# A change to a kernel

A Trainium2 kernel in raw Bass. Each change is traced through the code before it is run; then its result is given, and at the end why.

## The inputs

From the reference program:

~~~python
D_MODEL = 1024
BATCH = 1
SEQ = 256
DEPTH = 2
N_EVEN = (DEPTH + 1) // 2
N_ODD = DEPTH // 2
NORM_EPS = 1e-6
SSD_HEAD_DIM = 64
SSD_HEADS = 16
SSD_GROUPS = 2
SSD_HEADS_PER_GROUP = SSD_HEADS // SSD_GROUPS
SSD_STATE = 128
SSD_CHUNK = 128
CONV_WIDTH = 4
D_SSM = SSD_HEADS * SSD_HEAD_DIM
CONV_DIM = D_SSM + 2 * SSD_GROUPS * SSD_STATE
GLA_HEADS = 4
GLA_KEY_DIM = D_MODEL // 2
GLA_VAL_DIM = D_MODEL
GLA_HEAD_K = GLA_KEY_DIM // GLA_HEADS
GLA_HEAD_V = GLA_VAL_DIM // GLA_HEADS
GLA_GATE_RANK = 16
GLA_GATE_NORM = 16.0
GLA_CHUNK = 64
IN_SIZES = (D_SSM, CONV_DIM, SSD_HEADS, GLA_KEY_DIM, GLA_KEY_DIM, GLA_VAL_DIM, GLA_VAL_DIM, GLA_GATE_RANK)
IN_COLS = sum(IN_SIZES)
MIX_WIDTH = D_SSM + GLA_VAL_DIM
MLA_HEADS = 16
MLA_NOPE = 64
MLA_ROPE = 32
MLA_V = 64
MLA_Q_RANK = 384
MLA_KV_RANK = 256
ROPE_THETA = 10000.0
ATTN_BLOCK = 128
FFN_HIDDEN = -(-(8 * D_MODEL) // (3 * 256)) * 256
N_RET_HEADS = 4
RET_HEAD_DIM = 128
RET_WIDTH = N_RET_HEADS * RET_HEAD_DIM
def setup_inputs(seed=0):
    out = dict(first_inputs(seed))
    for name, value in second_inputs(seed + 1).items():
        if name != "x":
            out[name + "_2"] = value
    return out
def setup_inputs(seed=0):
    import zlib
    import numpy as np
    out = dict(_drawn_inputs(seed))
    spreads = {}
    factors = {'ssd_norm': 3.811,
     'gla_gk_b': 2.731,
     'gla_norm': 6.016,
     'mix_norm_odd': 8.0,
     'q_lora_norm': 8.0,
     'kv_lora_norm': 8.0,
     'q_nope_norm': 8.0,
     'q_rope_norm': 8.0,
     'k_nope_norm': 8.0,
     'k_rope_norm': 8.0,
     'ffn_norm': 2.72,
     'ret_norm_g_2': 31.237,
     'pool_scale_2': 22.693,
     'conv_b_pw1_2': 31.591,
     'conv_b_dw_2': 46.308,
     'conv_ln_g_2': 108.736,
     'conv_ln_b_2': 200.0,
     'conv_b_pw2_2': 200.0,
     'mixer_norm_g_2': 2.877,
     'ffn_norm_g_2': 8.0}
    for name, (base, spread) in spreads.items():
        noise = np.random.default_rng([zlib.crc32(name.encode()), seed]).standard_normal(out[name].shape)
        drawn = base * np.exp(spread * noise) if base else spread * noise
        out[name] = jnp.asarray(drawn.astype(out[name].dtype))
    for name, factor in factors.items():
        out[name] = (out[name] * factor).astype(out[name].dtype)
    return out
~~~

## The kernel

This version passes the check below. Parts that the changes do not touch are left out, as marked.

~~~python
from contextlib import ExitStack
import numpy as np
import concourse.bass as bass
from concourse import mybir
F32 = mybir.dt.float32
F32R = mybir.dt.float32r
I32 = mybir.dt.int32
U32 = mybir.dt.uint32
ALU = mybir.AluOpType
ACT = mybir.ActivationFunctionType
AX = mybir.AxisListType.X
P = 128
EPS = 1e-6
NR = 3
NH = 3
CH = 2048
# ... lines 17 to 19 left out
for _name, _n in (("mix_norm_even", 8), ("conv_w", 48), ("conv_b", 12), ("ssd_norm", 8), ("gk_b", 4),
# ... lines 21 to 90 left out
    def at(self, name):
        return self.value.get(name, (None, 0))
# ... lines 93 to 100 left out
class Ring:
# ... lines 102 to 107 left out
    def take(self, name, bank=None, keep=False):
# ... lines 109 to 116 left out
        if keep:
            self.kept.add(bank)
# ... lines 119 to 121 left out
        self.arena, self.at = arena, 0
# ... lines 123 to 133 left out
def f32(ap):
    return ap.bitcast(F32)
class SsdTiles:
    def __init__(self, arena):
        room = Room(arena)
        self.xbc = room(12 * 259, 12)
# ... lines 140 to 144 left out
        self.S = room(1536, 2, 3)
# ... lines 146 to 154 left out
        self.acc = cut(arena[:, a:a + 3072], 12)
# ... lines 156 to 225 left out
def build(nc, d_x, d_ws, d_cols, d_c0, d_c1, d_c2, d_gkw2, d_poolw, d_rows, d_pos, d_out):
    ctx = ExitStack()
    with ctx:
        def sb(name, shape, dt=F32):
            return ctx.enter_context(nc.sbuf_tensor(name, shape, dt))
        raw = sb("raw", [P, NR, CH])
        whi = sb("whi", [P, NH, CH], F32R)
        wlo = sb("wlo", [P, NH, CH], F32R)
# ... lines 234 to 239 left out
        arena = sb("arena", [P, 24700])
        banks = [ctx.enter_context(nc.psum_tensor(f"pb{i}", [P, 512], F32)) for i in range(8)]
        keys = [f"{e}.{s}" for e in ("pe", "act", "dve", "pool") for s in STAGES]
        keys += ["act.hi", "dve.lo"] + [f"sp.raw{i}" for i in range(NR)] + [f"sp.{n}" for n in LOADS] + ["sp.out"]
        tally = Tally({k: ctx.enter_context(nc.semaphore("s_" + k.replace(".", "_"))) for k in keys})
        sig, at, last = tally.sig, tally.at, tally.last
# ... lines 246 to 258 left out
        def col(name, i=0, n=1, parts=P):
            a = COLS[name][0] + i
            return cols[0:parts, a:a + n]
# ... lines 262 to 271 left out
        def sp_program(e):
# ... lines 273 to 275 left out
            for n in (1, 0, 2):
                e.dma_start(raw[:, n, 0:width(n)], d_ws[n, :, 0:width(n)]).then_inc(*sig(f"sp.raw{n}", f"raw{n}", by=16))
# ... lines 278 to 281 left out
            for n in range(3, len(PLAN)):
# ... lines 283 to 296 left out
                e.wait_ge(*at(f"lo{n - NR}"))
                if n == 4:
                    e.wait_ge(*at("lo1.b"))
                e.dma_start(raw[:, n % NR, 0:width(n)], d_ws[n, :, 0:width(n)]).then_inc(
                    *sig(f"sp.raw{n % NR}", f"raw{n}", by=16))
# ... lines 302 to 306 left out
        def pe_program(e):
# ... lines 308 to 313 left out
            def weights(n):
                e.wait_ge(*at(f"lo{n}"))
                w, k = width(n), PLAN[n][2]
                return cut(whi[:, n % NH, 0:w], k), cut(wlo[:, n % NH, 0:w], k)
# ... lines 318 to 396 left out
            def ssd_stage():
# ... lines 398 to 406 left out
                def turn_xs(t, c):
                    b = claim(f"xs{t}{c}")
                    e.wait_ge(*at("conv2"))
                    for i in range(4):
                        m = tr(b[:, 128 * i:128 * i + 128], T.xbc[:, 4 * c + i, 3 + 128 * t:131 + 128 * t])
                    m.then_inc(*sig(key, f"xsT{t}{c}"))
                def decays(n):
                    c, g, hh = SSD_UNITS[n]
                    if hh == 0:
                        b = claim(f"cb{c}{g}")
                        cs = slice(3 + 128 * c, 131 + 128 * c)
                        e.matmul(b[:, 0:128], T.xbc[:, 8 + g, cs], T.xbc[:, 10 + g, cs], start=True,
# ... lines 419 to 426 left out
                def outputs(n):
# ... lines 428 to 446 left out
                    else:
                        b = claim(f"off{g}")
                        e.wait_ge(*at("pv1"))
                        e.matmul(b[:, :], T.xbc[:, 10 + g, 131:259], T.pv[:, g, :], start=True,
# ... lines 451 to 514 left out
                for i in range(4):
# ... lines 516 to 519 left out
                    if i == 3:
# ... lines 521 to 523 left out
                        for g in range(2):
                            m = tr(b[:, 128 * g:128 * g + 128], T.xbc[:, 8 + g, 3:131])
# ... lines 526 to 776 left out
            def conf_stage():
# ... lines 778 to 780 left out
                tap = [0]
                def taps(ft):
                    b = claim(f"tp{ft}", keep=True)
                    e.wait_ge(*at(f"up{ft}"))
                    for w in range(31 - ON_PE[ft], 31):
                        e.wait_ge(*at(f"dg{tap[0]}"))
                        m = e.matmul(b[:, 0:256], T.diag[:, tap[0] % NG, :], T.up[:, ft, w:w + 256],
                                     start=w == 31 - ON_PE[ft], stop=w == 30)
                        m.then_inc(*sig(key, f"tap{tap[0]}", *([f"tpm{ft}"] if w == 30 else [])))
                        tap[0] += 1
# ... lines 791 to 814 left out
                            ft = 2 * j + i
                            m = tr(b[:, 256 * i + 128 * t:256 * i + 128 * t + 128], T.dn[:, t, 128 * ft:128 * ft + 128])
                    m.then_inc(*sig(key, f"ctm{j}"))
                bs = open_out(6)
                ring.over = (0, 1, 2, 3)
                turn(0)
                for j in range(4):
                    if j < 3:
                        turn(j + 1)
                    rows_out(key, 6, CHUNK["pw2", j], bs, (2 * j, 2 * j + 1), (f"clo{2 * j}", f"clo{2 * j + 1}"),
                             j == 0, j == 3)
            ssd_stage()
            ffn_stage(0)
            mla_stage()
            ffn_stage(1)
            ret_stage()
            ffn_stage(2)
            conf_stage()
            ffn_stage(3)
        def act_program(e):
            def hi(n):
                if n >= len(PLAN):
                    return
                e.wait_ge(*at(f"raw{n}"))
                if n >= NH:
                    e.wait_ge(*at(f"done{n - NH}"))
                e.activation(whi[:, n % NH, 0:width(n)], raw[:, n % NR, 0:width(n)], ACT.Copy).then_inc(
                    *sig("act.hi", f"hi{n}"))
            def run(key, name, out, a, func, **kw):
                e.activation(out, a, func, **kw).then_inc(*sig(key, *([name] if name else [])))
            def own():
                e.wait_ge(*last("act"))
            def squares(key, s, t, c, spot):
                e.wait_ge(*at(xname(s, t, c)))
                i = 2 * t + c
                run(key, f"sq{s}.{t}{c}", banks[spot][:, :], xt[:, t, half(c)], ACT.Square, accum_out=st[:, i:i + 1])
                if s:
                    tally.value[f"out{s - 1}.{t}{c}.gone"] = at(f"sq{s}.{t}{c}")
            def fill_x(key, s, gname, g0):
                for i in range(4):
                    e.wait_ge(*at(f"xT{s}.{i}"))
                    for j in range(2):
                        k = 2 * i + j
                        run(key, f"xhi{s}.{k}", ahi[:, k, :], bank(f"xT{s}.{i}")[:, 256 * j:256 * j + 256], ACT.Copy,
                            scale=col(gname, g0 + k))
            def fill(key, turned, slots, names, gains, free=None):
                e.wait_ge(*at(turned))
                if free is not None:
                    e.wait_ge(*at(f"done{free}"))
                for j, slot in enumerate(slots):
                    kw = {} if gains[j] is None else {"scale": gains[j]}
                    run(key, names[j], ahi[:, slot, :], bank(turned)[:, 256 * j:256 * j + 256], ACT.Copy, **kw)
            def ssd_stage():
                key, T = "act.ssd", ssd
                for t in range(2):
                    for c in range(2):
                        squares(key, 0, t, c, 2 * t + c)
                for t in range(2):
                    e.wait_ge(*at(f"r0.{t}"))
                    run(key, f"ssd.xn{t}0", T.zs[:, t, 0:512], xt[:, t, 0:512], ACT.Copy, scale=st[:, 4 + t:5 + t])
                e.wait_ge(*at("in.cols"))
                fill_x(key, 0, "mix_norm_even", 0)
                hi(0)
                hi(2)
                def exps(n):
                    e.wait_ge(*at(f"d{n}"))
                    run(key, f"e{n}", T.M[:, n % 3, :], T.M[:, n % 3, :], ACT.Exp)
                def pv_copy(g):
                    e.wait_ge(*at(f"pvm{g}"))
                    run(key, f"pv{g}", T.pv[:, g, :], bank(f"pv{g}")[:, :], ACT.Copy)
                    tally.value[f"pv{g}.gone"] = at(f"pv{g}")
                def head_squares(h):
                    e.wait_ge(*at(f"o{h}"))
                    for t in range(2):
                        i = 12 + 2 * h + t
                        if h or t:
                            own()
                        run(key, f"osq{h}", T.X[:, 0:256], bank(f"o{h}")[:, 256 * t:256 * t + 256], ACT.Square,
                            accum_out=st[:, i:i + 1])
                for j in range(6):
                    hi(3 + j)
                    b = bank(f"cv{j}")
                    e.wait_ge(*at(f"cv{j}"))
                    if j == 0:
                        e.wait_ge(*at("zpad"))
                    run(key, None, T.xbc[:, 2 * j:2 * j + 2, 3:259], cut(b[:, :], 2), ACT.Copy)
                    for i in range(2):
                        ft = 2 * j + i
                        run(key, f"acc{ft}", T.acc[:, ft, :], b[:, 256 * i:256 * i + 256], ACT.Identity,
                            scale=col("conv_w", 36 + ft), bias=col("conv_b", ft))
                    tally.value[f"cv{j}.gone"] = at(f"acc{2 * j + 1}")
                    if j == 1:
                        e.wait_ge(*at("nabs"))
                        run(key, "u", T.u, T.nabs, ACT.Exp)
                        run(key, "ea", T.ea[:, 0:16], col("a_log", 0, 16), ACT.Exp)
                    if j == 2:
                        e.wait_ge(*at("w1"))
                        run(key, "lw", T.lw, T.w1, ACT.Ln)
                        e.wait_ge(*at("gk"))
                        for h in range(4):
                            run(key, f"X{h}", T.X[:, 256 * h:256 * h + 256],
                                bank(f"gk{h // 2}")[:, 256 * (h % 2):256 * (h % 2) + 256], ACT.Identity,
                                bias=col("gk_b", h))
                        tally.value["gk0.gone"], tally.value["gk1.gone"] = at("X1"), at("X3")
                    if j == 4:
                        e.wait_ge(*at("U0"))
                        run(key, "U1", T.U, T.U, ACT.Exp)
                    if j == 5:
                        e.wait_ge(*at("acol"))
                        run(key, "eac", T.eac, T.acol, ACT.Exp)
                        e.wait_ge(*at("U2"))
                        run(key, "U3", T.U, T.U, ACT.Ln)
                for i, dst in enumerate((T.k, T.k, T.q, T.q)):
                    hi(9 + i)
                    e.wait_ge(*at(f"kq{i}"))
                    run(key, f"kq{i}.gone", dst[:, half(i % 2)], bank(f"kq{i}")[:, :], ACT.Copy)
                    if i < 2:
                        e.wait_ge(*at("conv"))
                        for j in ((0,), (1, 2))[i]:
                            run(key, f"conv{j}", T.xbc[:, 4 * j:4 * j + 4, 3:259], T.acc[:, 4 * j:4 * j + 4, :],
                                ACT.Silu)
                    else:
                        for c in range(2):
# ... lines 938 to 944 left out
                for c in range(2):
                    hi(13 + 2 * c)
# ... lines 947 to 954 left out
                    hi(14 + 2 * c)
# ... lines 956 to 962 left out
                for c in range(4):
                    hi(17 + 2 * c)
# ... lines 965 to 975 left out
                    hi(18 + 2 * c)
# ... lines 977 to 988 left out
                def turn(j):
                    slots = [(8 + 2 * j) % 12, (9 + 2 * j) % 12]
                    gains = [col("gla_norm", i) if j < 4 else col("ssd_norm", 2 * (j - 4) + i) for i in range(2)]
# ... lines 992 to 1000 left out
                for j in range(8):
                    hi(CHUNK["w_out", 0] + j + 2)
# ... lines 1003 to 1009 left out
            def ffn_stage(f):
# ... lines 1011 to 1017 left out
                for j in range(12):
                    if j < 11:
                        hi(CHUNK[f"gate{f}", j] + 2)
# ... lines 1021 to 1030 left out
                        hi(CHUNK[f"up{f}", j] + 2)
# ... lines 1032 to 1040 left out
                    if j:
                        hi(CHUNK[f"down{f}", j - 1] + 2)
                for c in range(2):
                    squares(key, s + 1, 0, c, 4 + c)
            def mla_stage():
# ... lines 1046 to 1049 left out
                hi(n0 + 2)
                hi(n0 + 3)
# ... lines 1052 to 1058 left out
                hi(n0 + 4)
# ... lines 1060 to 1068 left out
                fill(key, "cqT.0", [8, 9], ["cqhi0", "cqhi1"], [col("q_lora", 0), col("q_lora", 1)])
                fill(key, "cqT.1", [10], ["cqhi2"], [col("q_lora", 2)])
                for bi, (kind, h0, nh, d, o0) in enumerate(MLA_BLOCKS):
                    if kind == "q":
                        hi(CHUNK["w_uq", bi] + 2)
                    elif bi in (3, 5):
                        hi(CHUNK["w_ukv", (bi - 3) // 2] + 2)
# ... lines 1076 to 1090 left out
                    if bi == 0:
                        fill(key, "kvT.0", [11, 0], ["kvhi0", "kvhi1"], [col("kv_lora", 0), col("kv_lora", 1)])
                    if bi == 4:
                        root(key, 9)
                def turn_heads(hp):
                    e.wait_ge(*at(f"qT{hp}"))
                    run(key, f"qh{hp}", T.qT[0:96, 2 * hp:2 * hp + 2, :], cut(bank(f"qt{hp}")[0:96, :], 2), ACT.Copy,
                        scale=col("qfull", 0, 1, 96))
# ... lines 1099 to 1129 left out
                for j in range(4):
                    if j < 3:
                        turn(j + 1)
                    hi(CHUNK["w_o", j] + 2)
# ... lines 1134 to 1140 left out
            def ret_stage():
# ... lines 1142 to 1144 left out
                for i, dst in enumerate((T.q, T.k, T.v, T.g, T.u)):
                    n = CHUNK["ret_w_in", 2 * i]
                    hi(n + 2)
# ... lines 1148 to 1155 left out
                    hi(n + 3)
# ... lines 1157 to 1180 left out
                for i in range(4):
                    e.wait_ge(*at(f"pwm{i}"))
                    run(key, f"phi{i}", ahi[:, 4 + i, :], bank(f"pw{i}")[:, 0:256], ACT.Copy, scale=col("pool_scale", i))
                for j in range(2):
                    hi(CHUNK["mix_w_out", j] + 2)
                for j in range(2):
                    fill(key, f"roT.{j}", [2 * j, 2 * j + 1], [f"rhi{2 * j}", f"rhi{2 * j + 1}"],
                         [col("ret_norm", 2 * j), col("ret_norm", 2 * j + 1)])
                for j in range(2):
                    hi(CHUNK["mix_w_out", 2 + j] + 2)
                for c in range(2):
                    squares(key, 5, 0, c, 4 + c)
            def conf_stage():
# ... lines 1194 to 1199 left out
                tap = [0]
                def diagonals(ft):
                    for w in range(31 - ON_PE[ft], 31):
                        if tap[0] >= NG:
                            e.wait_ge(*at(f"tap{tap[0] - NG}"))
                        run(key, f"dg{tap[0]}", T.diag[:, tap[0] % NG, :], ident, ACT.Copy, scale=col("w_dw", 8 * w + ft))
                        tap[0] += 1
                for p in range(10):
                    if p < 8:
                        hi(CHUNK["pw1", p] + 2)
                    if p >= 2:
                        diagonals(p - 2)
                    if p < 8 and p % 2:
                        e.wait_ge(*at(f"p1m{p}"))
                        for i in range(2):
# ... lines 1215 to 1217 left out
                            run(key, f"sg{ft}", T.sg[:, i, :], bank(f"p1.{p}")[:, 256 * i:256 * i + 256], ACT.Sigmoid,
                                bias=col("b_pw1", 8 + ft))
                        tally.value[f"p1.{p}.gone"] = at(f"sg{p}")
                        for i in range(2):
                            ft = p - 1 + i
                            e.wait_ge(*at(f"up{ft}"))
                            run(key, f"tap0.{ft}", T.cv[:, ft, :], T.up[:, ft, 0:256], ACT.Identity, scale=col("w_dw", ft),
                                bias=col("b_dw", ft))
                def turn(j):
                    e.wait_ge(*at(f"ctm{j}"))
                    for i in range(2):
                        ft = 2 * j + i
                        run(key, f"cz{ft}", T.cv[:, ft, :], bank(f"ct{j}")[:, 256 * i:256 * i + 256], ACT.Silu,
                            scale=col("ln_g", ft), bias=col("ln_b", ft))
# ... lines 1232 to 1235 left out
                for j in range(4):
                    if j < 3:
                        turn(j + 1)
                    hi(CHUNK["pw2", j] + 2)
# ... lines 1240 to 1250 left out
        def dve_program(e):
            def own():
                e.wait_ge(*last("dve"))
            def lo(n):
                if n >= len(PLAN):
                    return
                e.wait_ge(*at(f"hi{n}"))
                e.tensor_tensor(wlo[:, n % NH, 0:width(n)], raw[:, n % NR, 0:width(n)], f32(whi[:, n % NH, 0:width(n)]),
                                ALU.subtract).then_inc(*sig("dve.lo", f"lo{n}"))
            def tt(key, names, out, a, b, op):
                e.tensor_tensor(out, a, b, op).then_inc(*sig(key, *names))
            def ts(key, names, out, a, s1, op0, s2=None, op1=None):
                if op1 is None:
                    e.tensor_scalar(out, a, s1, None, op0).then_inc(*sig(key, *names))
                else:
                    e.tensor_scalar(out, a, s1, s2, op0, op1).then_inc(*sig(key, *names))
            def stt(key, names, out, a, s, b, op0, op1):
                e.scalar_tensor_tensor(out=out, in0=a, scalar=s, in1=b, op0=op0, op1=op1).then_inc(*sig(key, *names))
            def copy(key, names, out, a):
                e.tensor_copy(out, a).then_inc(*sig(key, *names))
            def recip(key, names, a):
                e.reciprocal(a, a).then_inc(*sig(key, *names))
            def sum_squares(key, s, t):
                e.wait_ge(*at(f"sq{s}.{t}1"))
                tt(key, [f"ss{s}.{t}"], st[:, 4 + t:5 + t], st[:, 2 * t:2 * t + 1], st[:, 2 * t + 1:2 * t + 2], ALU.add)
            def fill_x(key, s, gname, g0):
                for k in range(8):
                    i, j = k // 2, k % 2
                    e.wait_ge(*at(f"xhi{s}.{2 * i + 1}"))
                    stt(key, [f"xlo{s}.{k}"] + ([f"xT{s}.{i}.gone"] if j else []), alo[:, k, :],
                        bank(f"xT{s}.{i}")[:, 256 * j:256 * j + 256], col(gname, g0 + k), f32(ahi[:, k, :]), ALU.mult,
                        ALU.subtract)
            def fill(key, turned, slots, his, los, gains):
                for j, slot in enumerate(slots):
                    names = [los[j]] + ([turned + ".gone"] if j == len(slots) - 1 else [])
                    src = bank(turned)[:, 256 * j:256 * j + 256]
                    e.wait_ge(*at(his[-1]))
                    if gains[j] is None:
                        tt(key, names, alo[:, slot, :], src, f32(ahi[:, slot, :]), ALU.subtract)
                    else:
                        stt(key, names, alo[:, slot, :], src, gains[j], f32(ahi[:, slot, :]), ALU.mult, ALU.subtract)
            def residual(key, s, t):
                for c in range(2):
                    e.wait_ge(*at(f"sum{s}.{t}{c}"))
                    v = xt[:, t, half(c)]
                    tt(key, [f"x{s + 1}.{t}{c}"], v, v, bank(f"out{s}.{t}{c}")[:, :], ALU.add)
            def ssd_stage():
                key, T = "dve.ssd", ssd
                for t in range(2):
                    sum_squares(key, 0, t)
                for t in range(2):
                    e.wait_ge(*at(f"r0.{t}"))
                    ts(key, [f"ssd.xn{t}1"], T.zs[:, t, 512:1024], xt[:, t, 512:1024], st[:, 4 + t:5 + t], ALU.mult)
                e.wait_ge(*at("raw1"))
                copy(key, ["hi1"], whi[:, 1, :], raw[:, 1, :])
                own()
                e.tensor_tensor(wlo[:, 1, 0:1024], raw[:, 1, 0:1024], f32(whi[:, 1, 0:1024]), ALU.subtract).then_inc(
                    *sig("dve.lo", "lo1"))
                e.wait_ge(*at("in.cols"))
                fill_x(key, 0, "mix_norm_even", 0)
                lo(0)
                lo(2)
# ... lines 1313 to 1325 stand in the diff
                    if n >= 3:
                        e.wait_ge(*at(f"y{n - 3}"))
                    own()
                    for i in range(4):
                        h = 16 * c + 8 * g + 4 * hh + i
                        ts(key, [f"d{n}", f"dec{n}.gone"], T.M[:, n % 3, 128 * i:128 * i + 128],
                           bank(f"dec{n}")[:, 128 * i:128 * i + 128], T.acol[:, h:h + 1], ALU.subtract, 0.0, ALU.min)
                def masked(n):
                    c, g, hh = SSD_UNITS[n]
                    m = T.M[:, n % 3, :]
                    if hh == 0:
                        e.wait_ge(*at(f"cb{c}{g}"))
                        own()
                        tt(key, [f"cb{c}{g}.gone"], T.cb4, bank(f"cb{c}{g}")[:, 0:128], UM, ALU.mult)
                    e.wait_ge(*at(f"e{n}"))
                    own()
                    if c == 0:
                        w = slice(512 * g + 256 * hh, 512 * g + 256 * hh + 256)
                        tt(key, [], cut(T.xdte[:, w], 4), cut(T.xdt[:, 0, w], 4),
                           cut(m, 4)[:, :, 127:128].to_broadcast([P, 4, 64]), ALU.mult)
                        own()
                    tt(key, [f"masked{n}"], cut(m, 4), cut(m, 4), bc(T.cb4, [P, 4, 128], 1), ALU.mult)
                def add_y(c, g):
                    gsl = half(g)
                    if c == 1:
                        tmp = T.xdte[:, gsl]
                        e.wait_ge(*at(f"off{g}"))
                        e.wait_ge(*at("eac"))
                        tt(key, [f"off{g}.gone"], cut(tmp, 8), cut(bank(f"off{g}")[:, :], 8),
                           bc(T.eac[:, 16 + 8 * g:24 + 8 * g], [P, 8, 64], 2), ALU.mult)
                        own()
                        tt(key, [], T.xs[:, 1, gsl], T.xs[:, 1, gsl], tmp, ALU.add)
                    e.wait_ge(*at(f"y{4 * c + 2 * g + 1}"))
                    own()
                    tt(key, [f"Y{c}{g}", f"Y{c}{g}.gone"], T.xs[:, c, gsl], T.xs[:, c, gsl], bank(f"Y{c}{g}")[:, :],
                       ALU.add)
                def states(h):
                    s_ = T.S[:, h % 2]
                    e.wait_ge(*at(f"st{h}"))
                    if h >= 2:
                        e.wait_ge(*at(f"o{h - 2}"))
                    own()
                    copy(key, [], s_[:, 0, :], bank(f"stA{h}")[:, 0:256])
                    own()
                    stt(key, [f"stB{h}.gone"], s_[:, 1, :], s_[:, 0, :], T.dec[:, 4 * h + 1:4 * h + 2],
                        bank(f"stB{h}")[:, 0:256], ALU.mult, ALU.add)
                    own()
                    stt(key, [f"S{h}", f"stA{h}.gone"], s_[:, 2, :], s_[:, 1, :], T.dec[:, 4 * h + 2:4 * h + 3],
                        bank(f"stA{h}")[:, 256:512], ALU.mult, ALU.add)
                def head(h):
                    vs = slice(256 * h, 256 * h + 256)
                    e.wait_ge(*at(f"rh{h}"))
                    e.wait_ge(*at("gz1.1.gone"))
                    for t in range(2):
                        i = 12 + 2 * h + t
                        stt(key, [f"yg{h}", f"o{h}.gone"], T.gs[:, t, vs], bank(f"o{h}")[:, 256 * t:256 * t + 256],
# ... lines 1382 to 1389 stand in the diff
                            tt(key, ["glT.gone"], T.dtr[:, 16 * t:16 * t + 16], bank("glT")[:, 32 * t + 16:32 * t + 32],
                               col("dt_bias", 0, 16), ALU.add)
                        own()
                        stt(key, ["nabs"], T.nabs, T.dtr, -1.0, T.dtr, ALU.mult, ALU.min)
                    if j == 1:
                        e.wait_ge(*at("u"))
                        ts(key, ["w1"], T.w1, T.u, 1.0, ALU.add)
                        own()
                        ts(key, [], T.dm, T.w1, 1.0, ALU.subtract)
                        own()
                        ts(key, [], T.e0, T.dm, 0.0, ALU.is_equal)
                        own()
                        tt(key, [], T.dm, T.dm, T.e0, ALU.add)
                        own()
                        recip(key, [], T.dm)
                    if j == 2:
                        e.wait_ge(*at("lw"))
                        own()
                        tt(key, [], T.lw, T.lw, T.e0, ALU.add)
                        own()
                        tt(key, [], T.lw, T.lw, T.u, ALU.mult)
                        own()
                        tt(key, [], T.lw, T.lw, T.dm, ALU.mult)
                        own()
                        stt(key, [], T.dt, T.dtr, 0.0, T.lw, ALU.max, ALU.add)
                        e.wait_ge(*at("ea"))
                        own()
                        stt(key, ["a"], cut(T.a, 2), cut(T.dt, 2), -1.0, bc(T.ea[:, 0:16], [P, 2, 16], 1), ALU.mult,
                            ALU.mult)
                    if j == 3:
                        e.wait_ge(*at("X3"))
                        stt(key, ["U0"], T.U, T.X, -1.0, T.X, ALU.mult, ALU.min)
                    if j == 4:
                        e.wait_ge(*at("acolm"))
                        copy(key, ["acol", "acol.gone"], T.acol, bank("acol")[:, 0:32])
                        own()
                        ts(key, [], T.X, T.X, 0.0, ALU.min)
                        e.wait_ge(*at("U1"))
                        ts(key, ["U2"], T.U, T.U, 1.0, ALU.add)
                    if j == 5:
                        e.wait_ge(*at("U3"))
                        own()
                        tt(key, [], T.U, T.X, T.U, ALU.subtract)
                for i in range(4):
                    lo(9 + i)
                    if i == 0:
                        own()
                        for h in range(4):
                            hs = slice(256 * h, 256 * h + 256)
                            e.tensor_tensor_scan(T.X[:, hs], reset, T.U[:, hs], 0.0, ALU.mult, ALU.add).then_inc(
                                *sig(key, "cum"))
                lo(13)
                e.wait_ge(*at("btT"))
                for t in range(2):
                    e.wait_ge(*at(f"xs{t}1.gone"))
                    tt(key, ["xdt"], cut(T.xdt[:, t, :], 16), cut(T.xs[:, t, :], 16),
                       bc(T.dt[:, 16 * t:16 * t + 16], [P, 16, 64], 2), ALU.mult)
                    own()
                    tt(key, [], cut(T.xs[:, t, :], 16), cut(T.xs[:, t, :], 16),
                       bc(col("d_skip", 0, 16), [P, 16, 64], 2), ALU.mult)
                decays(0)
                lo(14)
# ... lines 1452 to 1456 left out
                stt(key, ["q"], T.q, T.q, 128.0 ** -0.5, T.U, ALU.mult, ALU.mult)
                own()
                tt(key, ["Uend"], cut(T.U, 16), cut(T.X, 16)[:, :, 63:64].to_broadcast([P, 16, 64]), cut(T.X, 16),
                   ALU.subtract)
                lo(15)
                masked(1)
                decays(2)
                lo(16)
# ... lines 1465 to 1472 left out
                lo(17)
                masked(3)
                decays(4)
                lo(18)
# ... lines 1477 to 1485 left out
                lo(19)
# ... lines 1487 to 1489 left out
                lo(20)
# ... lines 1491 to 1495 left out
                lo(21)
# ... lines 1497 to 1499 left out
                lo(22)
# ... lines 1501 to 1503 left out
                lo(23)
                head(3)
                lo(24)
                def turn(j):
                    slots = [(8 + 2 * j) % 12, (9 + 2 * j) % 12]
                    gains = [col("gla_norm", i) if j < 4 else col("ssd_norm", 2 * (j - 4) + i) for i in range(2)]
# ... lines 1510 to 1522 left out
                for j in range(8):
                    lo(CHUNK["w_out", 0] + j + 2)
# ... lines 1525 to 1528 left out
            def ffn_stage(f):
                s, key = 2 * f + 1, f"dve.ffn{f}"
                def add_halves(name, out):
                    for i in range(2):
                        v = out[:, 256 * i:256 * i + 256]
                        e.wait_ge(*at(f"{name}.{i}.fix"))
                        tt(key, [f"{name}.{i}.gone"], v, v, bank(f"{name}.{i}")[:, 0:256], ALU.add)
# ... lines 1536 to 1541 left out
                for j in range(12):
                    if j < 11:
                        lo(CHUNK[f"gate{f}", j] + 2)
# ... lines 1545 to 1549 left out
                        lo(CHUNK[f"up{f}", j] + 2)
# ... lines 1551 to 1558 left out
                        for i in range(2):
                            slot = 8 + (2 * j + i) % 4
                            e.wait_ge(*at(f"f{f}.hhi{j}.{i}"))
                            tt(key, [f"f{f}.hlo{j}.{i}"], alo[:, slot, :], ffn.hh[:, j % 2, 256 * i:256 * i + 256],
                               f32(ahi[:, slot, :]), ALU.subtract)
                    if j:
                        lo(CHUNK[f"down{f}", j - 1] + 2)
# ... lines 1566 to 1569 left out
            def mla_stage():
# ... lines 1571 to 1575 left out
                for base, g in ((0, "q_rope_norm"), (4, "k_rope_norm")):
                    for i, (tab, a) in enumerate(((T.cos, 0), (T.sin, 16), (T.cos, 16), (T.sin, 0))):
                        tt(key, ["tabs"], T.tabs[base + i], tab, bc(col(g, a, 16), [P, 2, 16], 1), ALU.mult)
                n0 = CHUNK["w_dqkv", 0]
                lo(n0 + 2)
                lo(n0 + 3)
                lo(n0 + 4)
# ... lines 1583 to 1585 left out
                fill(key, "cqT.0", [8, 9], ["cqhi0", "cqhi1"], ["cqlo0", "cqlo1"], [col("q_lora", 0), col("q_lora", 1)])
                fill(key, "cqT.1", [10], ["cqhi2"], ["cqlo2"], [col("q_lora", 2)])
# ... lines 1588 to 1605 left out
                for bi, (kind, h0, nh, d, o0) in enumerate(MLA_BLOCKS):
                    if kind == "q":
                        lo(CHUNK["w_uq", bi] + 2)
                    elif bi in (3, 5):
                        lo(CHUNK["w_ukv", (bi - 3) // 2] + 2)
                    for t in range(2 if kind != "v" else 0):
# ... lines 1612 to 1615 left out
                        e.tensor_reduce(scales(i), cut(T.sqb[t], nh), AX, ALU.add).then_inc(*sig(key, f"red{i}"))
                        if i >= 2:
                            finish(i - 2)
                    if bi == 0:
                        fill(key, "kvT.0", [11, 0], ["kvhi0", "kvhi1"], ["kvlo0", "kvlo1"],
                             [col("kv_lora", 0), col("kv_lora", 1)])
# ... lines 1622 to 1625 left out
                def turn_heads(hp):
                    e.wait_ge(*at(f"kT{hp}"))
                    ts(key, [f"kh{hp}", f"kt{hp}.gone"], T.kT[0:96, 2 * hp:2 * hp + 2, :], cut(bank(f"kt{hp}")[0:96, :], 2),
                       col("kfull", 0, 1, 96), ALU.mult)
                def attend(i):
# ... lines 1631 to 1637 left out
                    tt(key, [f"S{i}.gone"], cut(S, nh), cut(bank(f"S{i}")[:, :], nh),
                       bc(T.maskadd[:, 256 - nk:256], [P, nh, nk], 1), ALU.add)
# ... lines 1640 to 1675 left out
                for j in range(4):
                    if j < 3:
                        turn(j + 1)
                    lo(CHUNK["w_o", j] + 2)
                for t in range(2):
                    residual(key, 2, t)
            def ret_stage():
# ... lines 1683 to 1694 left out
                def angles(off, dst, name):
                    fl = dst.rearrange("p a b -> p (a b)")
                    own()
                    ts(key, [], T.kk, T.ang, 1 / (2 * np.pi), ALU.mult, off, ALU.add)
                    own()
                    ts(key, [], T.kk, T.kk, 12582912.0, ALU.add)
                    own()
                    ts(key, [], T.kk, T.kk, 12582912.0, ALU.subtract)
                    own()
                    stt(key, [], fl, T.kk, -p1, T.ang, ALU.mult, ALU.add)
                    own()
                    stt(key, [], fl, T.kk, -p2, fl, ALU.mult, ALU.add)
                    own()
                    stt(key, [], fl, T.kk, -p3, fl, ALU.mult, ALU.add)
                    own()
                    ts(key, [], fl, fl, off * 2 * np.pi, ALU.add)
                    own()
                    ts(key, [name], fl, fl, 3.1415925, ALU.min, -3.1415925, ALU.max)
                def rotate(src, rot, t, name):
# ... lines 1714 to 1721 left out
                    tt(key, [], r4[:, :, 0:64], r4[:, :, 0:64], tmp4, ALU.subtract)
# ... lines 1723 to 1726 left out
                    tt(key, [name], r4[:, :, 64:128], r4[:, :, 64:128], tmp4, ALU.add)
                for i in range(5):
                    n = CHUNK["ret_w_in", 2 * i]
                    lo(n + 2)
# ... lines 1731 to 1743 left out
                    lo(n + 3)
# ... lines 1745 to 1774 left out
                tt(key, ["bi1.gone"], ro[:, 1, :], ro[:, 1, :], bank("bi1")[:, :], ALU.add)
                moments(1)
                for i in range(4):
                    e.wait_ge(*at(f"phi{i}"))
                    stt(key, [f"plo{i}", f"pw{i}.gone"], alo[:, 4 + i, :], bank(f"pw{i}")[:, 0:256], col("pool_scale", i),
                        f32(ahi[:, 4 + i, :]), ALU.mult, ALU.subtract)
                e.wait_ge(*at("rp3.1.gone"))
                for t in range(2):
                    e.wait_ge(*at(f"rr{t}"))
                    for h in range(4):
                        i = 4 * t + h
                        a = ro[:, t, 128 * h:128 * h + 128]
                        ts(key, [], a, a, T.mv[:, 2 * i:2 * i + 1], ALU.subtract, T.mv[:, 2 * i + 1:2 * i + 2], ALU.mult)
                    own()
                    tt(key, [f"ro{t}"], ro[:, t, :], ro[:, t, :], T.g[:, t, :], ALU.mult)
                for j in range(2):
                    lo(CHUNK["mix_w_out", j] + 2)
                for j in range(2):
                    fill(key, f"roT.{j}", [2 * j, 2 * j + 1], [f"rhi{2 * j}", f"rhi{2 * j + 1}"],
                         [f"rlo{2 * j}", f"rlo{2 * j + 1}"], [col("ret_norm", 2 * j), col("ret_norm", 2 * j + 1)])
                for j in range(2):
                    lo(CHUNK["mix_w_out", 2 + j] + 2)
                for t in range(2):
                    residual(key, 4, t)
            def conf_stage():
# ... lines 1800 to 1807 left out
                def tap(ft, w):
                    e.wait_ge(*at(f"tap0.{ft}" if w == 1 else f"dwt{ft}"))
                    stt(key, [f"dwt{ft}"], T.cv[:, ft, :], T.up[:, ft, w:w + 256], col("w_dw", 8 * w + ft), T.cv[:, ft, :],
                        ALU.mult, ALU.add)
                def add_taps(ft):
                    e.wait_ge(*at(f"tpm{ft}"))
                    e.wait_ge(*at(f"dwt{ft}"))
                    tt(key, [f"dw{ft}", f"tp{ft}.gone"], T.cv[:, ft, :], T.cv[:, ft, :], bank(f"tp{ft}")[:, 0:256], ALU.add)
# ... lines 1816 to 1818 left out
                for p in range(10):
                    if p < 8:
                        lo(CHUNK["pw1", p] + 2)
# ... lines 1822 to 1824 left out
                    if p < 8 and p % 2:
                        e.wait_ge(*at(f"p1m{p - 1}"))
                        for i in range(2):
                            ft = p - 1 + i
                            e.wait_ge(*at(f"sg{ft}"))
                            stt(key, [f"up{ft}"] + ([f"p1.{p - 1}.gone"] if i else []), T.up[:, ft, 30:286],
                                bank(f"p1.{p - 1}")[:, 256 * i:256 * i + 256], col("b_pw1", ft), T.sg[:, i, :], ALU.add,
# ... lines 1832 to 1836 left out
                    if p in (1, 4, 6):
                        pair = {1: (0, 1), 4: (2, 3), 6: (4, 5)}[p]
                        for w in range(1, 12):
                            for ft in pair:
                                tap(ft, w)
                    if p in (2, 5, 7):
                        pair = {2: (0, 1), 5: (2, 3), 7: (4, 5)}[p]
                        for w in range(12, 19):
                            for ft in pair:
                                tap(ft, w)
                    if p == 9:
                        for w in range(1, 14):
                            for ft in (6, 7):
                                tap(ft, w)
# ... lines 1851 to 1856 left out
                for c in range(2):
                    for t in range(2):
                        e.wait_ge(*at(f"cr{t}"))
                        ts(key, [f"ln{t}{c}.gone", f"dn{c}"], T.dn[:, t, half(c)], bank(f"ln{t}{c}")[:, :],
                           T.mv[:, 2 * t:2 * t + 1], ALU.subtract, T.mv[:, 2 * t + 1:2 * t + 2], ALU.mult)
                def turn(j):
                    for ft in (2 * j, 2 * j + 1):
                        e.wait_ge(*at(f"chi{ft}"))
                        tt(key, [f"clo{ft}"], alo[:, ft, :], T.cv[:, ft, :], f32(ahi[:, ft, :]), ALU.subtract)
                turn(0)
                for j in range(4):
                    if j < 3:
                        turn(j + 1)
                    if j == 2:
                        e.wait_ge(*at("in.rows"))
                        for t in range(2):
                            tt(key, [], xt[:, t, :], xt[:, t, :], T.rows, ALU.add)
                    lo(CHUNK["pw2", j] + 2)
                own()
                for t in range(2):
                    residual(key, 6, t)
            ssd_stage()
            ffn_stage(0)
            mla_stage()
            ffn_stage(1)
            ret_stage()
            ffn_stage(2)
            conf_stage()
            ffn_stage(3)
            sum_squares("dve.end", 8, 1)
            e.wait_ge(*at("in.fg"))
            for t in range(2):
                e.wait_ge(*at(f"r8.{t}"))
                stt("dve.end", [f"end.{t}"], final_x[:, t, :], xt[:, t, :], st[:, 4 + t:5 + t], final_g, ALU.mult, ALU.mult)
        def pool_program(e):
            e.memset(mhalf, -0.5).then_inc(*sig("pool.ssd"))
            def own():
                e.wait_ge(*last("pool"))
            def tt(key, names, out, a, b, op):
                e.tensor_tensor(out, a, b, op).then_inc(*sig(key, *names))
            def power(key, name, ap):
                own()
                tt(key, [name], ap, ap, mhalf.to_broadcast([P, ap.shape[1]]), ALU.pow)
            def rstd(key, name, ap, n):
                e.tensor_scalar(ap, ap, 1.0 / n, EPS, ALU.mult, ALU.add).then_inc(*sig(key))
                power(key, name, ap)
            def rstd_x(key, s):
                for t in range(2):
                    e.wait_ge(*at(f"ss{s}.{t}"))
                    rstd(key, f"r{s}.{t}", st[:, 4 + t:5 + t], 1024)
            def rope(key, x1, x2, tab, ra, rb, name):
                cg1, sg2, cg2, sg1 = tab
                tt(key, [], ra, x2, sg2, ALU.mult)
                tt(key, [], rb, x1, sg1, ALU.mult)
                own()
                tt(key, [], x1, x1, cg1, ALU.mult)
                tt(key, [], x2, x2, cg2, ALU.mult)
                own()
                tt(key, [], x1, x1, ra, ALU.subtract)
                tt(key, [name], x2, x2, rb, ALU.add)
            def ssd_stage():
                key, T = "pool.ssd", ssd
                rstd_x(key, 0)
                e.wait_ge(*at("hi1"))
                tt(key, ["lo1.b"], wlo[:, 1, 1024:2048], raw[:, 1, 1024:2048], f32(whi[:, 1, 1024:2048]), ALU.subtract)
                e.memset(T.xbc[:, :, 0:3], 0.0).then_inc(*sig(key, "zpad"))
                e.memset(T.sT[:, :], 0.0).then_inc(*sig(key, "zsT"))
                for h in range(4):
                    e.wait_ge(*at(f"osq{h}"))
                    rstd(key, f"rh{h}", st[:, 12 + 2 * h:14 + 2 * h], 256)
                e.wait_ge(*at("zsq"))
                rstd(key, "rz", st[:, 8:12], 512)
            def mla_stage():
                key, T = "pool.mla", mla
                rstd_x(key, 2)
                e.wait_ge(*at("qsq"))
                rstd(key, "mla.rq", st[:, 8:10], 384)
                e.wait_ge(*at("ksq"))
                rstd(key, "mla.rkv", st[:, 10:12], 256)
                rstd(key, "mla.rk", st[:, 12:14], 32)
                e.wait_ge(*at("kr1"))
                rope(key, T.kr[:, :, 0:16], T.kr[:, :, 16:32], T.tabs[4:8], cut(T.PT[0][:, 0:32], 2),
                     cut(T.PT[1][:, 0:32], 2), "kr.rope")
                own()
                for t in range(2):
                    e.tensor_copy(T.kf[:, t, :, 64:96], bc(T.kr[:, t, :], [P, 16, 32], 1)).then_inc(*sig(key))
                e.wait_ge(*at("qrope"))
                rope(key, T.qt[:, :, :, 64:80], T.qt[:, :, :, 80:96], [bc(x, [P, 2, 16, 16], 2) for x in T.tabs[0:4]],
                     T.ra4, T.rb4, "heads.rope")
            rstds = [("pool.ffn0", 1), ("pool.ffn1", 3), ("pool.ffn2", 5), ("pool.ffn3", 7)]
            ssd_stage()
            rstd_x(*rstds[0])
            mla_stage()
            rstd_x(*rstds[1])
            rstd_x("pool.ret", 4)
            for t in range(2):
                vv = cut(ret.mv[:, 8 * t:8 * t + 8], 4)[:, :, 1]
                e.wait_ge(*at(f"mv{t}"))
                e.tensor_scalar(vv, vv, EPS, None, ALU.add).then_inc(*sig("pool.ret"))
                power("pool.ret", f"rr{t}", vv)
            rstd_x(*rstds[2])
            rstd_x("pool.conf", 6)
            for t in range(2):
                vv = conf.mv[:, 2 * t + 1:2 * t + 2]
                e.wait_ge(*at(f"cmv{t}"))
                e.tensor_scalar(vv, vv, EPS, None, ALU.add).then_inc(*sig("pool.conf"))
                power("pool.conf", f"cr{t}", vv)
            rstd_x(*rstds[3])
            rstd_x("pool.end", 8)
        for program in (sp_program, pe_program, act_program, dve_program, pool_program):
            program(Dry())
        tally.again()
        block = ctx.enter_context(nc.Block())
        block.sync(sp_program)
        block.tensor(pe_program)
        block.vector(dve_program)
        block.scalar(act_program)
        block.gpsimd(pool_program)
def shape_constants():
    i = np.arange(P)
    c0 = np.zeros((P, NC0), np.float32)
    c0[:, 0:128] = np.eye(P)
    c0[:, 128:256] = i[:, None] <= i[None, :]
# ... lines 1980 to 2005 left out
def pack_inputs(a):
# ... lines 2007 to 2030 left out
    put("conv_w", a["conv_w"])
# ... lines 2032 to 2048 left out
    for name, key in (("qfull", "q_nope_norm"), ("kfull", "k_nope_norm")):
# ... lines 2050 to 2076 left out
~~~

## The check

Each version is built for the chip and then run in the instruction-level simulator with its race detector on. The run must end, and the outputs must be finite and agree with the reference within bounds. A version can fail by a data race, a semaphore race, a deadlock, NaN or inf, wrong values, a read of memory that it has not written, or a refusal by the build. The simulator fills memory that was never written with NaN and refuses most reads of bytes that still belong to an earlier tile.

## Change 1, to the kernel above

~~~diff
--- before.py
+++ after.py
@@ -1313,13 +1313,12 @@
                 e.wait_ge(*at("in.c0"))
                 e.wait_ge(*at("small"))
                 copy(key, ["gl", "small.gone"], T.glT[0:32, :], bank("small")[0:32, 0:256])
-                def conv(ft):
-                    e.wait_ge(*at(f"acc{ft}"))
+                def conv(j):
                     for w in range(3):
-                        if w:
-                            own()
-                        stt(key, ["conv"], T.acc[:, ft, :], T.xbc[:, ft, w:w + 256], col("conv_w", 12 * w + ft),
-                            T.acc[:, ft, :], ALU.mult, ALU.add)
+                        for ft in (2 * j, 2 * j + 1):
+                            e.wait_ge(*at(f"tap{ft}" if w else f"acc{ft}"))
+                            stt(key, ["conv", f"tap{ft}"], T.acc[:, ft, :], T.xbc[:, ft, w:w + 256],
+                                col("conv_w", 12 * w + ft), T.acc[:, ft, :], ALU.mult, ALU.add)
                 def decays(n):
                     c, g, hh = SSD_UNITS[n]
                     e.wait_ge(*at(f"dec{n}"))
@@ -1382,8 +1381,7 @@
                             st[:, i:i + 1], T.gs[:, t, vs], ALU.mult, ALU.mult)
                 for j in range(6):
                     lo(3 + j)
-                    conv(2 * j)
-                    conv(2 * j + 1)
+                    conv(j)
                     if j == 0:
                         e.wait_ge(*at("glT"))
                         for t in range(2):
~~~

### Trace

1. The diff, hunk by hunk.
- Hunk 1 (DVE `ssd_stage`): `conv(ft)` becomes `conv(j)`. The loop order is now `w` outer and `ft in (2j, 2j+1)` inner. The wait on `acc{ft}` moves inside the loop for w = 0. `own()` for w > 0 is replaced by a wait on `tap{ft}`, and each `stt` also records the name `tap{ft}`. It touches `T.acc[:, ft, :]`, `T.xbc[:, ft, w:w+256]`, `conv_w` columns, the semaphores `dve.ssd` and `act.ssd`, and the tally names `tap0` to `tap11`.
- Hunk 2: the two calls `conv(2*j)` and `conv(2*j+1)` become one call `conv(j)`, for j = 0..5.

2. Operands. The `stt` arguments are the same expressions as before: out and in1 `T.acc[:, ft, :]`, in0 `T.xbc[:, ft, w:w + 256]`, scalar `col("conv_w", 12 * w + ft)`.
- `acc` is 3072/12 = 256 wide, and `xbc` is 259 wide, so w = 2 reads columns 2..257.
- The column index runs from 0 to 12·2+11 = 35, inside the 48 columns of `conv_w`. ACT uses 36 + ft.
- Each ft still gets w = 0, 1, 2 in that order, and there are still 36 instructions, so the arithmetic and the total on `dve.ssd` are unchanged.

3. How names resolve. `at` returns `self.value.get(name, (None, 0))`. The programs run once with `Dry()` in the order sp, pe, act, dve, pool, then `tally.again()`, then for real. The bodies of `sig` and `again` are left out. Two things follow from printed passing code:
- SP and PE wait on names that later-traced programs record (`lo{n}`, `conv2`), so values from the dry pass are available in the real pass.
- `tap(ft, w)` in DVE `conf_stage` waits on `dwt{ft}` and records `dwt{ft}` again on each trip. If `at` gave the final dry value there, w = 2 would wait on a count that only a later instruction of its own queue reaches. So a name is overwritten at each `sig`, and `at` returns the latest record in trace order.

4. First trip, j = 0, with the `dve.ssd` count at c before the call.
- (w0, ft0): waits `acc0`, count c+1, `tap0` = c+1.
- (w0, ft1): waits `acc1`, count c+2, `tap1` = c+2.
- (w1, ft0): waits `tap0` = c+1, count c+3.
- (w1, ft1): waits c+2, count c+4.
- (w2, ft0): waits c+3, count c+5.
- (w2, ft1): waits c+4, count c+6.

Is a stale `tap{ft}` ever read by DVE? No: w = 0 takes the `acc{ft}` branch and records `tap{ft}` before w = 1 reads it. Every read-modify-write of `acc[:, ft]` waits for the count of the previous one. Trip j = 3 (ft 6, 7) and trip j = 5 (ft 10, 11) have the same shape.

5. Removed `own()` calls. They waited for the last DVE signal before w = 1 and w = 2. Did they order anything besides the chain on `acc[:, ft]`?
- The neighbours before `conv` are `lo(3 + j)`, which writes `wlo`, and the `if j == …` blocks of the previous trip.
- The neighbours after are those blocks. j = 1 starts with a wait on `u` and writes `w1`, reading only `T.u`. j = 2 and j = 5 call `own()`. j = 3 waits on `X3`, and j = 4 waits on `acolm`.
- At j = 4, `ts(T.X, T.X, min)` after the `U0` read of `T.X` has its own `own()` in front. `U2` waits on `U1`, which ACT produced after `U0`.
- After the loop, the scan at i = 0 has `own()`.

None of these touches `acc` or `xbc`, and each dependent pair carries its own wait.

6. Reads of `xbc`. ACT writes `T.xbc[:, 2j:2j+2, 3:259]` through `run(key, None, ...)` on `act.ssd`, before `acc{ft}` on the same semaphore. The Trainium skill, page "PSUM — Partial Sum Buffer", states that the ScalarE queue is strict FIFO and that an engine-attached increment fires on completion. The count `acc{ft}` therefore includes that copy. `zpad` is waited on by ACT at j = 0, ahead of `acc0`. The ACT consumer `e.wait_ge(*at("conv"))` gets the last record, the 36th `stt`, as before.

7. Is the name `tap{ft}` already in use? PE `conf_stage` has `m.then_inc(*sig(key, f"tap{tap[0]}", ...))`, and ACT `diagonals` has `if tap[0] >= NG: e.wait_ge(*at(f"tap{tap[0] - NG}"))`. The counter starts at `tap = [0]`, so these names are `tap0`, `tap1` and upward, and the first twelve equal the new names. `tap0.{ft}` contains a dot and is distinct.

8. Which record does ACT see? In the dry pass PE records `tap0..` on the PE conf key, then ACT runs, then DVE overwrites `tap0..tap11` with `dve.ssd` values. The real pass is registered as `block.sync`, `block.tensor`, `block.vector`, `block.scalar`, `block.gpsimd`.
- If the programs are traced in that order, PE records `tap{n}`, DVE overwrites indices 0..11, and ACT reads the DVE values.
- If the real pass reads only the dry table, DVE was also the last writer there, but step 3 already excludes that reading.

In the printed order, `at("tap0")` to `at("tap11")` in `diagonals` return `dve.ssd` counts that were reached long before, in the SSD stage.

9. Consequence in `diagonals`. The ACT Copy at `tap[0]` = k writes `T.diag[:, k % NG, :]`, which PE matmul k − NG reads as its stationary operand.
- For k = NG the wait should be for PE's `tap0`; it is now met at once. The same holds up to k = NG + 11.
- The number of PE taps: the printed DVE loops cover w = 1..18 for ft 0..5, leaving at most 12 taps each on PE. The values of `NG` and `ON_PE` are left out, but the guard and the modulo exist because the slots wrap.
- Does another line order the ACT write k after PE read k − NG? PE's `taps(ft)` waits on `up{ft}` and `dg{k}`, which runs from ACT to PE only. ACT's other waits in the loop are `hi(...)` (on `raw{n}` and `done{n - NH}`), `p1m{p}` and `up{ft}`. These stand between calls of `diagonals`, never inside one.
- If NG is below `ON_PE[0]`, writes 0 and NG are in the same call `diagonals(0)` with no wait between them, and slot 0 is overwritten unordered with matmul 0.
- If NG is larger, the order would depend on where PE places `taps(ft)` against the `pw1` matmuls, which is left out. All twelve unguarded writes would need such a chance cover.

The printed lines show a write-after-read on `T.diag` between ACT and PE that has lost its only printed guard.

10. Remaining places. PE never waits on `tap{n}`, so it is unaffected. No wait becomes harder to meet, because the substituted `dve.ssd` counts are reached in the first stage, so there is no deadlock. No space is added and no operand is new.

11. Weighing. The reordered convolution itself is closed by the `tap{ft}` and `acc{ft}` waits. The fault is the name collision: ACT's rewrite of `T.diag` slots for k = NG..NG+11 no longer waits for the PE matmuls that read them. The missing order exists on every schedule and arises before any wrong tap sum could reach the output. The forecast is a data race on `T.diag` in `conf_stage`.

Verdict before the run: it fails with a data race (chance of passing: 10 in 100).

### Result

The version failed with a data race.

~~~text
RaceCondition: Single-core race (core 0)
WRITE(arena) without proper synchronization with prior op READ(arena) which is PE instruction #5233, but this WRITE is only synchronized with PE instructions through #5232.
Prior Instruction I-6565 :  PE Matmult wait:S[s_act_conf]>=17 out=[dt.float32@pb7_set:[[512, 128], [1, 256]]] in=[dt.float32@arena_set+1043:[[24700, 128], [1, 256]], dt.float32@arena_set+7948:[[24700, 128], [1, 128]]] start_tensor_calc=True stop_tensor_calc=False tile_size=(128, 128) tile_position=(0, 0)  update:S[s_pe_conf]++1
Current Instruction I-12546 : ACT Activation wait:S[s_dve_ssd]>=19 out=[dt.float32@arena_set+7948:[[24700, 128], [1, 128]]] in=[dt.float32@c0_set:[[769, 128], [1, 128]], 0, dt.float32@cols_set+322:[[553, 128], [1, 1]], 0] func=ActivationFunctionType.Copy  update:S[s_act_conf]++1
~~~

## Trying a fix

Steps 7 to 9 found this fault. The message's ACT Activation is the Copy in `diagonals`, writing `arena_set+7948`; its wait `s_dve_ssd>=19` is the convolution's record of a reused `tap` name. The Matmult on `pb7_set`, PE #5233, still reads that slot. A repair must give the convolution unused names.

~~~diff
--- before.py
+++ after.py
@@ -1317,6 +1317,6 @@
                     for w in range(3):
                         for ft in (2 * j, 2 * j + 1):
-                            e.wait_ge(*at(f"tap{ft}" if w else f"acc{ft}"))
-                            stt(key, ["conv", f"tap{ft}"], T.acc[:, ft, :], T.xbc[:, ft, w:w + 256],
+                            e.wait_ge(*at(f"ssd.tap{ft}" if w else f"acc{ft}"))
+                            stt(key, ["conv", f"ssd.tap{ft}"], T.acc[:, ft, :], T.xbc[:, ft, w:w + 256],
                                 col("conv_w", 12 * w + ft), T.acc[:, ft, :], ALU.mult, ALU.add)
                 def decays(n):
~~~

With `ssd.tap{ft}` recorded and read only in the convolution, `at("tap0")` to `at("tap11")` in `diagonals` return the PE counts again, so each slot of `T.diag` is rewritten after its matmul. The convolution keeps its waits on each accumulator, and no semaphore, count or byte is added. The remaining risk is small: a second fault behind the first, such as a neighbour that relied on a removed `own()`, or a left-out line that uses the new name. Chance of passing: 93 in 100.

The patched version passed the check.

The run confirms that separate names for the convolution remove the race in the simulator; the patched version was not run on a chip. The patch cures the fault: ACT waits for the PE tap matmuls again. It gives up nothing of the change and adds no wait. "A repair must give the convolution unused names" is too strong, since renaming the `tap{tap[0]}` signals in PE and ACT `conf_stage` together would also separate them.

## Why change 1 failed

The rule comes from the code: one name table serves all engines, and `block.vector` is traced after `block.tensor` and before `block.scalar`. ACT therefore resolves a name that PE and DVE both record to DVE's record. In the original kernel only PE recorded these names, so the wait in `diagonals` resolved to a count that PE reached after the matmul that reads the slot.

A chip is exposed too: the Trainium skill, page "Trainium Architecture — The Big Picture", states that engines synchronize only through semaphores. The matmul could therefore read a later tap's diagonal, depending on timing (not run).

The trace in hindsight. Steps 7 to 9 decided it, and they hold. Step 4's c+5, the last record of `tap0`, matches the message's 19 with c = 14: 2 + 2 + 1 + 8 + 1 signals on `dve.ssd` before `conv(0)`.

Step 3 inferred the overwrite behaviour of the left-out `sig` and `again`; the wait on `s_dve_ssd` bears it out. Step 9 rested on the left-out `NG`, `ON_PE` and placement of `taps(ft)`; the message shows that a slot is rewritten without cover, but not the value of `NG`. Step 5 skipped the j = 0 block, which has its own `glT` wait and `own()`. The patched version keeps the new convolution order and passes, which agrees with steps 4 to 6.

To carry over. When a change adds a signal name to a name table shared by all engine programs, search the whole kernel for plain strings and f-strings that give the same name. On a match, follow the trace order to see which record each existing wait now resolves to.
